# A change to a kernel

A Trainium2 kernel in Tile for eight cores. Each change is traced through the code before it is run; then its result is given, and at the end why.

## The inputs

From the reference program:

~~~python
D_MODEL = 1024
BATCH = 1
SEQ = 1024
DEPTH = 1
HEAD_DIM = 64
NSA_HEADS = 8
NSA_GROUPS = 2
NSA_REP = NSA_HEADS // NSA_GROUPS
CMP_BLOCK = 32
CMP_STRIDE = 16
CMP_HIDDEN = 256
SEL_BLOCK = 64
SEL_TOPK = 16
NSA_WINDOW = 512
NSA_QBLOCK = 128
SWA_HEADS = 8
SWA_KV_HEADS = 2
SWA_REP = SWA_HEADS // SWA_KV_HEADS
SWA_WINDOW = 128
SWA_QBLOCK = 128
D_FF = 4 * D_MODEL
NUM_BUCKETS = 32
MAX_DISTANCE = 1024
N_BIAS_HEADS = NSA_HEADS + SWA_HEADS
RMS_EPS = 1e-6
NSA_Q_DIM = NSA_HEADS * HEAD_DIM
NSA_KV_DIM = NSA_GROUPS * HEAD_DIM
SWA_Q_DIM = SWA_HEADS * HEAD_DIM
SWA_KV_DIM = SWA_KV_HEADS * HEAD_DIM
IN_SIZES = (NSA_Q_DIM,) + (NSA_KV_DIM,) * 6 + (3 * NSA_HEADS, SWA_Q_DIM, SWA_KV_DIM, SWA_KV_DIM, D_MODEL, D_MODEL)
IN_DIM = int(sum(IN_SIZES))
IN_OFFSETS = tuple(int(o) for o in np.cumsum(IN_SIZES)[:-1])
kernel_name = 'hybrid_nsa_swa_sink_gated_block'
_drawn_inputs = setup_float32
def setup_float32(seed: int = 0) -> dict:
    key = jax.random.key(0)
    ks = jax.random.split(key, 20)
    nrm = lambda k, shape, scale: jax.random.normal(k, shape, jnp.float32) * scale
    gain = lambda k: 1.0 + nrm(k, (DEPTH, D_MODEL), 0.05)
    cin = CMP_BLOCK * HEAD_DIM
    return {
        'x': nrm(ks[0], (BATCH, SEQ, D_MODEL), 1.0),
        'norm_mix_pre': gain(ks[1]),
        'norm_mix_post': gain(ks[2]),
        'norm_mlp_pre': gain(ks[3]),
        'norm_mlp_post': gain(ks[4]),
        'w_in': nrm(ks[5], (DEPTH, D_MODEL, IN_DIM), D_MODEL ** -0.5),
        'cmp_pos_k': nrm(ks[6], (DEPTH, CMP_BLOCK, HEAD_DIM), 0.5),
        'cmp_w1_k': nrm(ks[7], (DEPTH, cin, CMP_HIDDEN), cin ** -0.5),
        'cmp_w2_k': nrm(ks[8], (DEPTH, CMP_HIDDEN, HEAD_DIM), CMP_HIDDEN ** -0.5),
        'cmp_pos_v': nrm(ks[9], (DEPTH, CMP_BLOCK, HEAD_DIM), 0.5),
        'cmp_w1_v': nrm(ks[10], (DEPTH, cin, CMP_HIDDEN), cin ** -0.5),
        'cmp_w2_v': nrm(ks[11], (DEPTH, CMP_HIDDEN, HEAD_DIM), CMP_HIDDEN ** -0.5),
        'attn_sinks': nrm(ks[12], (DEPTH, SWA_HEADS), 0.5),
        'rel_bias': nrm(ks[13], (NUM_BUCKETS, N_BIAS_HEADS), 0.5),
        'w_up_nsa': nrm(ks[14], (DEPTH, NSA_Q_DIM, D_MODEL), NSA_Q_DIM ** -0.5),
        'w_up_swa': nrm(ks[15], (DEPTH, SWA_Q_DIM, D_MODEL), SWA_Q_DIM ** -0.5),
        'w_out': nrm(ks[16], (DEPTH, D_MODEL, D_MODEL), D_MODEL ** -0.5),
        'w_mlp_in': nrm(ks[17], (DEPTH, D_MODEL, D_FF), D_MODEL ** -0.5),
        'w_mlp_out': nrm(ks[18], (DEPTH, D_FF, D_MODEL), D_FF ** -0.5),
    }
def setup_float32(seed=0):
    import zlib
    import numpy as np
    out = dict(_drawn_inputs(seed))
    spreads = {}
    factors = {'attn_sinks': 8.0}
    for name, (base, spread) in spreads.items():
        noise = np.random.default_rng([zlib.crc32(name.encode()), seed]).standard_normal(out[name].shape)
        drawn = base * np.exp(spread * noise) if base else spread * noise
        out[name] = jnp.asarray(drawn.astype(out[name].dtype))
    for name, factor in factors.items():
        out[name] = (out[name] * factor).astype(out[name].dtype)
    return out
def setup_inputs():
    return {k: jnp.asarray(v).astype(jnp.bfloat16) for k, v in setup_float32(0).items()}
~~~

## The kernel

This version passes the check below. Parts that the changes do not touch are left out, as marked.

~~~python
import ml_dtypes
import numpy as np
from contextlib import ExitStack
import concourse.bass as bass
from concourse import mybir
from concourse.libnrt import (
    TRN2_NUM_CORES_PER_NODE,
    PhysicalAddress,
    get_dma_mask_from_physical,
    logical_to_physical_core_id,
)
BF = mybir.dt.bfloat16
F32 = mybir.dt.float32
ACT = mybir.ActivationFunctionType
ALU = mybir.AluOpType
AX = mybir.AxisListType
GROUPS = [list(range(8))]
EPS = 1e-6
MASKED = -1e30
DEN_MIN, DEN_MAX, BIAS_MAX = 1e-12, 1e20, 40.0
ALL_IN_RANGE = 128 * 32 + 32 * 16
GUARD_ENGINES = (mybir.EngineType.PE, mybir.EngineType.Activation, mybir.EngineType.DVE)
BRANCHES = ("win", "swa", "cmp", "slc")
OFF_Q, OFF_KV, OFF_GN, OFF_QS, OFF_GA, OFF_GB = 0, 512, 1280, 1304, 2072, 3096
BUCKET_STARTS = list(range(16)) + [16, 21, 27, 35, 46, 59, 77, 99, 128, 166, 216, 280, 363, 470, 609, 790]
def input_shard_spec():
    return {
        "x": (None, ("core_a", "core_b", "hbm"), None),
        "w_up_nsa": (None, None, "hbm"),
        "w_up_swa": (None, None, "hbm"),
        "w_out": (None, "hbm", None),
        "w_mlp_in": (None, None, "hbm"),
        "w_mlp_out": (None, "hbm", None),
    }
def bucket(d):
    return int(np.searchsorted(np.asarray(BUCKET_STARTS), d, side="right") - 1)
# ... lines 37 to 53 left out
def cmp_mask():
    n = np.arange(64)[:, None]
    i = np.arange(514)[None, :]
    return ((i >= 8 * n + 16) & (n < 63)).astype(ml_dtypes.bfloat16)
def bcast(ap, n):
    return ap.unsqueeze(len(ap.shape)).to_broadcast(list(ap.shape) + [n])
def core_of_rank(arm, rank):
    logical = arm.logical - arm.logical % 8 + rank
    return logical_to_physical_core_id(logical % TRN2_NUM_CORES_PER_NODE, arm.node_id_4 & 1, trn_type="TRN2")
def kernel(tc, ins, outs):
# ... lines 64 to 66 left out
    w_in_k = ins["w_in"][0].rearrange("(k p) c -> p k c", p=128)
    pid = nc.partition_id()
    rep = pid // 2
    half = pid % 2
# ... lines 71 to 78 left out
    with es:
# ... lines 80 to 85 left out
        dp = es.enter_context(tc.tile_pool(name="dp", bufs=1, space=bass.MemoryType.DRAM))
        e1 = ExitStack()
        bank = [e1.enter_context(tc.tile_pool(name="pbank", bufs=8, space=bass.MemoryType.PSUM))]
        def bank_tile(shape, dtype, name):
            return bank[0].tile(shape, dtype, name=name, tag="bank")
        def after(d, e):
            tc.add_manual_dep(d.ins, e.ins.name, mybir.DependencyInfo(mybir.DependencyClass.Sync, mybir.DependencyReason.DATA),
                              reason="keep the DMA queues short")
        class Exchange:
            def __init__(self, outs, sems):
                self.outs = [o[:] for o in outs]
                self.cm = tc.collective(replica_groups=GROUPS, shared_outs=self.outs, sems=sems)
                self.cc = self.cm.__enter__()
                self.free = list(self.cc.sems)
            def close(self):
                self.cm.__exit__(None, None, None)
            def gather(self, dst, src):
                sem = self.free.pop(0)
                inc = self.cc.remote_dma_broadcast_einops(dst, src, remote_sem=sem, repeat="R p f -> S p R f")
                self.cc.wait_inc(sem, inc, acquire=[dst])
            def scatter(self, dst, src):
                sem = self.free.pop(0)
                inc = self.cc.remote_dma_broadcast_einops(dst, src, remote_sem=sem, rearrange="R p S f -> S p R f")
                self.cc.wait_inc(sem, inc, acquire=[dst])
            def tell_entered(self, token):
                sem = self.free.pop(0)
                told = self.cc.remote_sem_update_broadcast(sem).ins
                self.told = (sem, told.remote_sem_inc(), token)
            def wait_entered(self):
                sem, inc, token = self.told
                self.cc.wait_inc(sem, inc, acquire=[token[:]])
            def swap_with_partner(self, dst, src):
                sem = self.free.pop(0)
                engines = set()
                for arm in tc.SwitchCoreId([mybir.EngineType.Pool], n=128):
                    me, peer = arm.pa.phys, core_of_rank(arm, arm.logical % 8 ^ 1)
                    mask = get_dma_mask_from_physical(me, peer)
                    to = PhysicalAddress.from_phys(peer)
                    self.cc.remote_dma(dst, src, remote_sem=sem, pid=to.pnc, routing_id=to.rid, dma_engine_mask=mask)
                    engines.add(bin(mask).count("1"))
                assert len(engines) == 1, engines
                self.cc.wait_inc(sem, engines.pop(), acquire=[dst])
            def send_to_rank0(self, dsts, srcs):
                def mask(arm, rank):
                    return get_dma_mask_from_physical(core_of_rank(arm, rank), core_of_rank(arm, 0))
# ... lines 131 to 141 left out
        u_all = cp.tile([128, 2, 8, 128], BF, name="u_all")
        uo, up_ = u_all[:, 0], u_all[:, 1]
        kvA = al.tile([128, 8, 520], BF, name="kvA")
        kvB = al.tile([128, 8, 520], BF, name="kvB")
        qr = al.tile([128, 8, 128], BF, name="qr")
        hr = al.tile([128, 8, 70], F32, name="hr")
        hT = al.tile([128, 8, 64], BF, name="hT")
        orT = cp.tile([128, 8, 256], BF, name="orT")
        first = Exchange([up_, kvA, kvB, qr, hr, hT, orT], 7)
        xt = cp.tile([128, 1024], BF, name="xt")
# ... lines 152 to 154 left out
        ident = cp.tile([128, 128], BF, name="ident")
        g_.dma_start(out=ident[:], in_=c_ident[:, :])
        gpre = al.tile([8, 128], BF, name="gpre")
        gpre2 = al.tile([8, 128], BF, name="gpre2")
        sy.dma_start(out=gpre[:], in_=ins["norm_mix_pre"][0].rearrange("(k p) -> k p", p=128))
        oh = al.tile([33, 2, 896], BF, name="oh")
        sy.dma_start(out=oh[:], in_=c_oh[bass.ds(half, 1)].rearrange("o b h c -> b (o h) c"))
        tab = al.tile([33, 16], BF, name="tab")
        v.memset(tab[32:33], MASKED)
        g_.dma_start(out=tab[0:32], in_=ins["rel_bias"][:, :])
        wA, wB = (al.tile([128, 8, 256], BF, name=nm) for nm in ("wA", "wB"))
        wQ = al.tile([128, 8, 512], BF, name="wQ")
# ... lines 167 to 170 left out
        wgn = al.tile([128, 8, 24], BF, name="wgn")
        later.append(sy.dma_start(out=wgn[:], in_=w_in_k[:, :, OFF_GN:OFF_GN + 24]))
        w1 = al.tile([128, 2, 2, 2, 256], BF, name="w1")
        pos = al.tile([32, 2, 2, 64], BF, name="pos")
        w2 = al.tile([128, 2, 2, 64], BF, name="w2")
        misc = al.tile([128, 644], BF, name="misc")
        flip, mask = misc[:, 0:128], misc[0:64, 128:642]
        later.append(sy.dma_start(out=misc[:], in_=c_misc[:, :]))
        def w1_dmas():
            for ty, nm in enumerate(("k", "v")):
                w1d = ins["cmp_w1_" + nm][0].rearrange("(m o d) h -> d m o h", m=4, d=64)
                for g in range(2):
                    sy.dma_start(out=w1[64 * g:64 * g + 64, ty].rearrange("d a i h -> d (a i) h").unsqueeze(2), in_=w1d[:, :, bass.ds(pid, 1), :])
        sinks = al.tile([128, 8], BF, name="sinks")
        lkv = [al.tile([128, 520], BF, name=f"lkv{i}") for i in range(2)]
        for loc in lkv:
            g_.memset(loc[:, 256:520], 1.0)
        hb = al.tile([128, 8, 70], F32, name="hb")
        g_.memset(hb[:, :, 63], 0.0)
        vc = al.tile([64, 132], BF, name="vc")
        g_.memset(vc[:], 1.0)
        qz = [[al.tile([128, 4, 2, 64], BF, name=f"q{i}{g}") for g in range(2)] for i in range(2)]
# ... lines 193 to 195 left out
        epst = cp.tile([128, 2], F32, name="epst")
        v.memset(epst[:, 0:1], EPS)
        v.memset(epst[:, 1:2], 4 * EPS)
        warm = cp.tile([128, 1], F32, name="warm")
        s.activation(warm[:], epst[:, 0:1], ACT.Sqrt)
        def rstd_of(ssq, scale, name, eps):
            r = cp.tile([128, 1], F32, name=name)
            s.activation(r[:], ssq[:], ACT.Sqrt, bias=eps, scale=scale)
            ri = cp.tile([128, 1], F32, name=name + "i")
            v.reciprocal(ri[:], r[:])
            return ri
        def square_sum(src, name):
            sq = cp.tile([128, 2], F32, name=name + "2")
            s.activation(junk[:, 0:512], src[:, 0:512], ACT.Square, accum_out=sq[:, 0:1])
            v.scalar_tensor_tensor(junk[:, 512:1024], src[:, 512:1024], 1.0, src[:, 512:1024], op0=ALU.mult, op1=ALU.mult, accum_out=sq[:, 1:2])
            sm = cp.tile([128, 1], F32, name=name)
            v.tensor_tensor(sm[:], sq[:, 0:1], sq[:, 1:2], op=ALU.add)
            return sm
        def scaled_rows(dst, src, r):
            v.tensor_scalar(dst[:, 0:640], src[:, 0:640], r[:], None, op0=ALU.mult)
            s.activation(dst[:, 640:1024], src[:, 640:1024], ACT.Copy, scale=r[:])
        def transposed_scaled(src, gcol, dst, cut=5):
            tps = []
            for lo, hi in ((0, cut), (cut, 8)):
                tp = bank_tile([128, 5, 128], BF, "tp")
                for k in range(lo, hi):
                    t.transpose(tp[:, k - lo, :], src[:, k * 128:(k + 1) * 128], ident[:])
                tps.append(tp)
            d = v.tensor_tensor(dst[:, 0:cut], tps[0][:, 0:cut], bcast(gT[:, gcol:gcol + cut], 128), op=ALU.mult)
            for k in range(cut, 8):
                s.activation(dst[:, k], tps[1][:, k - cut], ACT.Copy, scale=gT[:, gcol + k:gcol + k + 1])
            return d
        zero = cp.tile([128, 512], BF, name="zero")
        v.memset(zero[:], 0.0)
        def keep_warm(n):
            for _ in range(n):
                ps = bank_tile([128, 512], F32, "idle")
                t.matmul(ps[:], zero[:, 0:128], zero[:], start=True, stop=True)
        keep_warm(11)
        junk = cp.tile([128, 1024], BF, name="junk")
        rs0 = rstd_of(square_sum(xt, "ss"), 1.0 / 1024, "rs0", epst[:, 0:1])
        gT = cp.tile([128, 16], F32, name="gT")
        etm = al.tile([33, 4], BF, name="etm")
        v.tensor_copy(out=etm[:].unsqueeze(2), in_=tab[:].rearrange("b (a r) -> b a r", r=4)[:, :, bass.ds(rep, 1)])
        fps = []
        for hk in range(2):
# ... lines 242 to 244 left out
            t.matmul(fy[:, 192:384], etm[:, 2:4], oh[:, hk, 704:896], start=True, stop=True)
            fps.append((fx, fy))
        gp_ps = bank_tile([128, 16], BF, "gp_ps")
        t.transpose(gp_ps[:, 0:8], gpre[0:8, :], ident[0:8, 0:8])
        un = cp.tile([128, 1024], BF, name="un")
# ... lines 250 to 255 left out
        g_.dma_start(out=gpre2[:], in_=ins["norm_mlp_pre"][0].rearrange("(k p) -> k p", p=128))
        for ty, nm in enumerate(("k", "v")):
            g_.dma_start(out=pos[:, ty, 0, :], in_=ins["cmp_pos_" + nm][0])
            g_.dma_start(out=w2[:, ty], in_=ins["cmp_w2_" + nm][0].rearrange("(h p) d -> p h d", p=128))
        g_.dma_start(out=sinks[:], in_=ins["attn_sinks"][0].unsqueeze(0).to_broadcast([128, 8]))
        uu = (uo, up_)
        fsb = al.tile([2, 2, 896], BF, name="fsb")
# ... lines 263 to 266 left out
        fd = dp.tile([2, 2, 896], BF, name="fd")
        sy.dma_start(out=fd[:], in_=fsb[:])
        fda = fd[:]
        hank = al.tile([128, 2, 832], BF, name="hank")
        w1_dmas()
        for hk in range(2):
            skew = bass.AP(tensor=fda.tensor, offset=fda.offset + hk * 896, ap=[[1, 64], [1792, 2], [1, 832]])
            sy.dma_start(out=hank[64 * (1 - hk):64 * (1 - hk) + 64], in_=skew)
        sel = al.tile([128, 2, 8], BF, name="sel")
        for i in range(2):
            v.tensor_copy(out=sel[:, i].unsqueeze(2), in_=ident[:].rearrange("p (m c) -> p m c", c=8)[:, bass.ds(half * 8, 8), bass.ds(rep + 4 * i, 1)])
        s.activation(warm[:], epst[:, 0:1], ACT.Exp)
        def kv_banks():
            return [bank_tile([128, 2, 128], F32, "kvp") for _ in range(2)]
        def kv_matmuls(ps, w, q):
            for k in range(8):
                t.matmul(ps[0][:, q], w[:, k, 0:128], uu[q][:, k, :], start=(k == 0 and q == 0), stop=(k == 7), skip_group_check=True)
            for k in range(8):
                t.matmul(ps[1][:, q], uu[q][:, k, :], w[:, k, 128:256], start=(k == 0 and q == 0), stop=(k == 7), skip_group_check=True)
        def kv_out(ps, i, every):
            loc = lkv[i]
            s.activation(loc[:, 0:256].rearrange("p (t c) -> p t c", t=2), ps[0][:], ACT.Copy)
            d = v.tensor_copy(out=loc[:, 256:520].rearrange("p (t c) -> p t c", t=2)[:, :, 2:130], in_=ps[1][:])
            first.gather(every[:], loc[:])
            return d
        def q_matmuls(q):
            for k4 in range(2):
                for r in range(4):
                    wr = wQ[:].rearrange("p k (g r d) -> p k g r d", g=2, r=4)[:, :, :, r, :]
                    for k in range(4 * k4, 4 * k4 + 4):
                        for g in range(2):
                            t.matmul(qp[r % 2][64 * g:64 * g + 64, r // 2, q, :], wr[:, k, g], uu[q][:, k, :],
                                     start=(k == 0 and q == 0 and r < 2), stop=(k == 7), skip_group_check=True)
        psA = kv_banks()
        kv_matmuls(psA, wA, 0)
        pos_ps = bank_tile([128, 2, 32], BF, "pos_ps")
        def positions():
            for ty in range(2):
                v.tensor_copy(out=pos[:, ty, 1], in_=pos[:, ty, 0])
                t.transpose(pos_ps[:, ty], pos[:, ty].rearrange("o g d -> o (g d)"), ident[0:32, 0:32])
            posT = al.tile([128, 2, 32], F32, name="posT")
            v.tensor_copy(out=posT[:], in_=pos_ps[:])
            posc = al.tile([128, 2, 2, 2], F32, name="posc")
            v.tensor_copy(out=posc[:].rearrange("p y a i -> p y (a i)").unsqueeze(3), in_=posT[:].rearrange("p y (m o) -> p y m o", m=4)[:, :, :, bass.ds(pid, 1)])
            return posc
        qp = [bank_tile([128, 2, 2, 128], F32, "qp") for _ in range(2)]
        q_matmuls(0)
        kv_matmuls(psA, wA, 1)
        kv_out(psA, 0, kvA)
        qsrc = al.tile([128, 4, 2, 2, 64], BF, name="qsrc")
        q_matmuls(1)
        for r in range(4):
            src = qp[r % 2][:, r // 2].rearrange("p q (h j) -> p h q j", h=2)
            if r % 2 == 0:
                v.tensor_copy(out=qsrc[:, r], in_=src)
            else:
                s.activation(qsrc[:, r], src, ACT.Copy)
        first.scatter(qr[:], qsrc[:].rearrange("p r h q j -> p (r h) (q j)"))
        posc = positions()
        psB = kv_banks()
        for q in range(2):
            kv_matmuls(psB, wB, q)
        lastB = kv_out(psB, 1, kvB)
        def key_tile(hi, kt):
            return 2 * (kt // 2) + hi, (kt % 2) ^ hi
        def k_of(kvx, hi, kt):
            r, q = key_tile(hi, kt)
            return kvx[:, r, 128 * q:128 * q + 128]
        def v_of(kvx, hi, kt, g):
            r, q = key_tile(hi, kt)
            o = 256 + 132 * q + 1 + 65 * g
            return kvx[:, r, o:o + 65]
# ... lines 339 to 345 left out
        ebs = al.tile([128, 2, 512], BF, name="ebs")
        ebn = al.tile([128, 2, 320], BF, name="ebn")
        ebw = al.tile([128, 2, 128], BF, name="ebw")
# ... lines 349 to 356 left out
        gnt = al.tile([24, 2, 2, 64], BF, name="gnt")
        s.activation(gnt[:], gnp[:].rearrange("p q (h j) -> p h q j", h=2), ACT.Tanh, scale=0.5)
        def gates_for_heads():
            gtp = pac.tile([128, 2, 24], BF, name="gtp", tag="acc")
            for h in range(2):
                t.transpose(gtp[:, h, :], gnt[:, h].rearrange("p q j -> p (q j)"), ident[0:24, 0:24])
            for h in range(2):
                for g in range(2):
                    v.tensor_copy(out=hb[:, :, 64:70].rearrange("p (r h) (g b) -> p h g r b", h=2, g=2)[:, h, g],
                                  in_=gtp[:, h, :].rearrange("p (g r b) -> p g r b", g=2, r=4)[:, g])
        floor = al.tile([128, 4, 2, 4], F32, name="floor")
        g_.memset(floor[:], DEN_MIN)
        g_.tensor_scalar(floor[:, 2, :, 0], misc[:, 642:644][:, bass.ds(half, 1)].to_broadcast([128, 2]), -DEN_MIN, DEN_MIN, op0=ALU.mult, op1=ALU.add)
        ones = al.tile([128, 1], BF, name="ones")
        g_.memset(ones[:], 1.0)
        tok = al.tile([32, 16], BF, name="tok")
        tok2 = al.tile([32, 16], BF, name="tok2")
        tcnt = al.tile([32, 1], F32, name="tcnt")
        tcntb = al.tile([32, 1], BF, name="tcntb")
        def check_biases():
            v.tensor_scalar(tok[:], tab[0:32], BIAS_MAX, None, op0=ALU.is_le)
            v.scalar_tensor_tensor(tok2[:], tab[0:32], -BIAS_MAX, tok[:], op0=ALU.is_ge, op1=ALU.mult, accum_out=tcnt[:])
            v.tensor_copy(out=tcntb[:], in_=tcnt[:])
        dens = al.tile([128, 4, 2, 4], F32, name="dens")
        keep_warm(5)
        esink = al.tile([128, 8], F32, name="esink")
        s.activation(esink[:], sinks[:], ACT.Exp)
        qT = [[q[:].rearrange("p k q j -> p (k q j)") for q in qs] for qs in qz]
        def queries(i):
            q4 = qr[:].rearrange("p (k i) (q j) -> p k i q j", i=2, q=2)[:, :, i]
            for g in range(2):
                q = qz[i][g]
                p0 = slice(64 * g, 64 * g + 64)
                if i == 0:
                    v.tensor_copy(out=q[p0], in_=q4[p0])
                else:
                    for tl in range(2):
                        s.activation(q[p0, :, tl, :], q4[p0, :, 1 - tl, :], ACT.Copy)
        queries(0)
        xc = al.tile([128, 2, 2, 64], BF, name="xc")
        xp = al.tile([128, 2, 2, 2, 64], BF, name="xp")
        def compress_inputs():
            kca = kvA[:].rearrange("p (k i) f -> p k i f", i=2)[:, :, 0, 0:256].rearrange("p k (q m c) -> p k q m c", q=2, c=8)
            for i in range(2):
                for q in range(2):
                    v.tensor_copy(out=xc[:, 0, i].rearrange("p (k q n) -> p k q n", k=4, q=2)[:, :, q].unsqueeze(3),
                                  in_=kca[:, :, q, bass.ds(half * 8, 8), bass.ds(rep + 4 * i, 1)])
            vsel = psm.tile([128, 8, 2, 8], F32, name="vsel", tag="sm")
            for tt in range(8):
                r, q = key_tile(0, tt)
                t.matmul(vsel[:, tt].rearrange("p i n -> p (i n)"), kvA[:, r, 256 + 132 * q + 2:256 + 132 * q + 130],
                         sel[:].rearrange("p i n -> p (i n)"), start=(tt == 0), stop=True, skip_group_check=True)
            v.tensor_copy(out=xc[:, 1].rearrange("p i (t n) -> p t i n", t=8), in_=vsel[:])
            for ab in range(2):
                v.tensor_tensor(xp[:, ab].rearrange("p y i n -> p y i n")[:, :, :, 0:63], xc[:, :, :, ab:63 + ab], bcast(posc[:, :, ab], 63), op=ALU.add)
        def hidden_partials():
            hp = [psm.tile([128, 2, 2, 64], F32, name="hp", tag="sm") for g in range(2)]
            for ty in range(2):
                for ht in range(2):
                    for ab in range(2):
                        for i in range(2):
                            for g in range(2):
                                t.matmul(hp[g][:, ht, ty, 0:63], w1[64 * g:64 * g + 64, ty, ab, i, 128 * ht:128 * ht + 128],
                                         xp[64 * g:64 * g + 64, ab, ty, i, 0:63],
                                         start=(i == 0 and ht == 0 and ty == 0 and ab == 0), stop=(ab == 1 and i == 1), skip_group_check=True)
            for g in range(2):
                dst = hb[:, :, 0:63].rearrange("p (h y g) n -> p g h y n", y=2, g=2)[:, g]
                (s.copy if g else v.tensor_copy)(out=dst, in_=hp[g][:, :, :, 0:63])
            first.scatter(hr[:], hb[:])
        def hidden_gelu():
            h4 = al.tile([128, 4, 64], F32, name="h4")
            g_.tensor_tensor(h4[:], hr[:, 0:4, 0:64], hr[:, 4:8, 0:64], op=ALU.add)
            h2 = al.tile([128, 2, 64], F32, name="h2")
            g_.tensor_tensor(h2[:], h4[:, 0:2], h4[:, 2:4], op=ALU.add)
            hx = al.tile([128, 64], F32, name="hx")
            g_.tensor_tensor(hx[:], h2[:, 0], h2[:, 1], op=ALU.add)
            hq = al.tile([128, 64], F32, name="hq")
            g_.tensor_tensor(hq[:], hx[:], hx[:], op=ALU.mult)
            g_.tensor_scalar(hq[:], hq[:], 0.044715, 1.0, op0=ALU.mult, op1=ALU.add)
            g_.tensor_tensor(hq[:], hq[:], hx[:], op=ALU.mult)
            return hx, hq
        def hidden_out(hx, hq):
            ht_ = al.tile([128, 64], F32, name="ht_")
            s.activation(ht_[:], hq[:], ACT.Tanh, scale=0.7978845608028654)
            g_.tensor_scalar(ht_[:], ht_[:], 0.5, 0.5, op0=ALU.mult, op1=ALU.add)
            hg = al.tile([128, 64], BF, name="hg")
            g_.tensor_tensor(hg[:], ht_[:], hx[:], op=ALU.mult)
            first.gather(hT[:], hg[:])
        kcT = al.tile([128, 64], BF, name="kcT")
        def compressed_kv():
            kvc = pmm.tile([128, 2, 512], F32, name="kvc", tag="mm")
            for g in range(2):
                for ht in range(2):
                    t.matmul(kvc[64 * g:64 * g + 64, 0, 0:64], w2[:, 0, ht, :], hT[:, 4 * ht + g, :], start=(ht == 0), stop=(ht == 1), skip_group_check=True)
            for g in range(2):
                for ht in range(2):
                    t.matmul(kvc[0:64, 1, 64 * g:64 * g + 64], hT[:, 4 * ht + 2 + g, :], w2[:, 1, ht, :], start=(ht == 0 and g == 0), stop=(ht == 1), skip_group_check=True)
            v.tensor_copy(out=kcT[:], in_=kvc[:, 0, 0:64])
            v.tensor_copy(out=vc[:, 2:130], in_=kvc[0:64, 1, 0:128])
        bulk = []
        def load(dst, src, dep=None):
            d = sy.dma_start(out=dst, in_=src)
            for e in ([bulk[-2]] if len(bulk) >= 2 else []) + ([dep] if dep is not None else []):
                after(d, e)
            bulk.append(d)
        wG = [wp.tile([128, 8, 512], BF, name=f"wG{i}") for i in range(2)]
        for ab, o in ((1, OFF_GB), (0, OFF_GA)):
            for i in range(2):
                load(wG[ab][:, 4 * i:4 * i + 4], w_in_k[:, 4 * i:4 * i + 4, bass.ds(half * 512 + o, 512)], dep=lastB)
        wup = [None, None]
        for ab, nm in ((1, "w_up_swa"), (0, "w_up_nsa")):
            wt = wp.tile([128, 4, 512], BF, name=nm)
            wv = ins[nm][0].rearrange("(g r d) c -> g d r c", g=2, r=4)
            for g in range(2):
                load(wt[64 * g:64 * g + 64], wv[g])
            wup[ab] = wt
        wout = wp.tile([128, 4, 1024], BF, name="wout")
        wov = ins["w_out"][0].rearrange("(k p) c -> p k c", p=128)
        for i in range(2):
            load(wout[:, 2 * i:2 * i + 2], wov[:, 2 * i:2 * i + 2])
        gB = []
        for nm in ("norm_mix_post", "norm_mlp_post"):
            gb = wp.tile([128, 1024], BF, name="gB" + nm)
            load(gb[:], ins[nm][0].unsqueeze(0).to_broadcast([128, 1024]))
            gB.append(gb)
        w1v = ins["w_mlp_in"][0].rearrange("(k p) c -> p k c", p=128)
        w2v = ins["w_mlp_out"][0].rearrange("(k p) c -> p k c", p=128)
        wm1 = [wp.tile([128, 8, 512], BF, name=f"wm1_{i}") for i in range(4)]
        def load_wm1(pieces, dep=None):
            for n in pieces:
                i, k = n // 2, n % 2
                load(wm1[i][:, 4 * k:4 * k + 4], w1v[:, 4 * k:4 * k + 4, 512 * i:512 * i + 512], dep=dep)
        load_wm1(range(3))
        e1.close()
        e2 = ExitStack()
        pmm = e2.enter_context(tc.tile_pool(name="pmm", bufs=2, space=bass.MemoryType.PSUM, reuse_waits="tile"))
        pac = e2.enter_context(tc.tile_pool(name="pac", bufs=1, space=bass.MemoryType.PSUM, reuse_waits="tile"))
        psm = e2.enter_context(tc.tile_pool(name="psm", bufs=2, space=bass.MemoryType.PSUM, reuse_waits="tile"))
        gsel = al.tile([128, 3, 2, 4], F32, name="gsel")
        esel = al.tile([128, 2], F32, name="esel")
        def gate_values():
            for b in range(3):
                v.tensor_scalar(gsel[:, b], hr[:, :, 64:70].rearrange("p (k i) (g b) -> p g k i b", i=2, b=3)[:, :, :, 0, b], 0.5, 0.5, op0=ALU.mult, op1=ALU.add)
            v.tensor_copy(out=esel[:].unsqueeze(2), in_=esink[:].rearrange("p (g r) -> p g r", g=2)[:, :, bass.ds(rep, 1)])
        class Branch:
            def __init__(self, nm, gate, sink=False):
                self.nm, self.gate, self.sink = nm, gate, sink
                self.acc = None
                self.o = al.tile([128, 4, 2, 64], BF, name="o" + nm)
                self.den = dens[:, BRANCHES.index(nm)]
            def sums(self, sink_term=None):
                base = self.acc[:]
                dn = bass.AP(tensor=base.tensor, offset=base.offset, ap=[base.ap[0], [577, 2], [66, 4]])
                if self.sink:
                    v.tensor_tensor(self.den, dn, bcast(esel[:], 4) if sink_term is None else sink_term, op=ALU.add)
                else:
                    v.tensor_scalar(self.den, dn, 1e-30, None, op0=ALU.max)
            def normalize(self, cf=None):
                a4 = self.acc[:, :, 0:264].rearrange("p g (q c) -> p g q c", c=66)[:, :, :, 1:65]
                if cf is None:
                    cf = ap_.tile([128, 2, 4], F32, name="cf")[:]
                    v.reciprocal(cf, self.den)
                    if self.gate is not None:
                        v.tensor_tensor(cf, cf, gsel[:, self.gate], op=ALU.mult)
                v.tensor_tensor(self.o[:].rearrange("p q g d -> p g q d"), a4, bcast(cf, 64), op=ALU.mult)
            def finish(self):
                self.sums()
                self.normalize()
        class Step:
            rows = 128
            def __init__(self, br, kvx, hi, q, eb, bias, width, kts):
                self.br, self.kvx, self.hi, self.q, self.eb, self.bias = br, kvx, hi, q, eb, bias
                self.parts, off = [], 0
                for kt in kts:
                    j0, j1 = 64 * kt, min(512, 64 * kt + width)
                    self.parts.append((kt, j0, j1, off))
                    off += j1 - j0
                self.n = off
                self.first = kts[0] == 0
                self.last = kts[-1] == 7
            def scores(self):
                self.st = pmm.tile([128, 2, 512], F32, name="st", tag="mm")
                for kt, j0, j1, off in self.parts:
                    for g in range(2):
                        t.matmul(self.st[:, g, off:off + j1 - j0], k_of(self.kvx, self.hi, kt), self.q[g][:, j0:j1], start=True, stop=True)
            def full_scores(self, less=None):
                self.st = pmm.tile([128, 2, 512], F32, name="st", tag="mm")
# ... lines 544 to 556 left out
            def max_into(self, mx):
                for kt, j0, j1, off in self.parts:
                    w = mx[:, :, j0:j1]
                    v.tensor_tensor(w, w, self.st[:, :, off:off + j1 - j0], op=ALU.max)
            def full_exp(self):
                self.pt = ap_.tile([128, 2, 512], BF, name="pt")
                s.activation(self.pt[:, :, 0:self.n], self.st[:, :, 0:self.n], ACT.Exp, scale=0.125)
            def exp(self):
                n = self.n
                self.pt = ap_.tile([128, 2, 512], BF, name="pt")
                s.activation(self.pt[:, :, 0:n], self.st[:, :, 0:n], ACT.Exp, scale=0.125)
                for kt, j0, j1, off in self.parts:
                    w = self.pt[:, :, off:off + j1 - j0]
                    v.tensor_tensor(w, w, self.eb[:, :, 0:j1 - j0], op=ALU.mult)
            def products(self):
                if self.first:
                    self.br.acc = pac.tile([128, 2, 512], F32, name="acc", tag="acc")
                pieces = [(g, qt, kt, off - j0, max(j0, 128 * qt), min(j1, 128 * qt + 128))
                          for kt, j0, j1, off in self.parts for g in range(2) for qt in range(4)]
                pieces = sorted((p for p in pieces if p[4] < p[5]), key=lambda p: p[4] - p[5])
                for g, qt, kt, o, a, b in pieces:
                    t.matmul(self.br.acc[a - 128 * qt:b - 128 * qt, g, 66 * qt + g:66 * qt + g + 65], self.pt[:, g, o + a:o + b],
                             v_of(self.kvx, self.hi, kt, g), start=(kt == 0 and qt == 0), stop=(kt == 7), skip_group_check=True)
        pc = al.tile([64, 2, 512], BF, name="pc")
        class CmpStep:
            last = True
            rows = 64
            def __init__(self, br, q):
                self.br, self.q = br, q
            def scores(self):
                self.st = pmm.tile([64, 2, 512], F32, name="stc", tag="mm")
                for g in range(2):
                    t.matmul(self.st[:, g, :], kcT[:], self.q[g], start=True, stop=True)
            def full_scores(self, less=None):
                self.st = pmm.tile([64, 2, 512], F32, name="stc", tag="mm")
                for g in range(2):
                    t.matmul(self.st[:, g, :], kcT[:], self.q[g], start=True, stop=True, skip_group_check=True)
                    t.matmul(self.st[:, g, :], ident[0:64, 0:64], away[:], start=False, stop=True, skip_group_check=True)
                    if less is not None:
                        for qt in range(4):
                            t.matmul(self.st[:, g, 128 * qt:128 * qt + 128], less[:, g, qt, 0:64], ident[:], start=False, stop=True, skip_group_check=True)
            def max_into(self, mx):
                v.tensor_tensor(mx[0:64], mx[0:64], self.st[:], op=ALU.max)
            def full_exp(self):
                self.pt = pc
                s.activation(self.pt[:], self.st[:], ACT.Exp, scale=0.125)
            def exp(self):
                self.pt = pc
                for g in range(2):
                    s.activation(self.pt[:, g], self.st[:, g], ACT.Exp, scale=0.125)
                    v.tensor_tensor(self.pt[:, g, :], self.pt[:, g, :], mask[:, bass.ds(half, 512)], op=ALU.mult)
            def products(self):
                self.br.acc = pmm.tile([128, 2, 512], F32, name="accc", tag="mm")
                for g in range(2):
                    for qt in range(4):
                        t.matmul(self.br.acc[:, g, 66 * qt + g:66 * qt + g + 65], self.pt[:, g, 128 * qt:128 * qt + 128], vc[:, 1 + 65 * g:66 + 65 * g],
                                 start=(qt == 0), stop=True, skip_group_check=True)
        def evacuate(ps, w, k4, engine_copy):
            engine_copy(out=oS[:, k4, 0, w].rearrange("p k q j -> p k (q j)"), in_=ps)
        def for_odd_cores(w):
            for q in range(2):
                v.tensor_copy(out=oS[:, :, 1, w, q, :], in_=oS[:, :, 0, w, 1 - q, :])
        def transposed(dst, qts, os_, first_, last):
            for i, o in enumerate(os_):
                for n, qt in enumerate(qts):
                    t.matmul(dst[:, n, :], o[:, qt].rearrange("p g d -> p (g d)"), ident[:], start=(first_ and i == 0 and n == 0),
                             stop=(last and i == len(os_) - 1), skip_group_check=True)
        def swa_out():
            ps = pmm.tile([128, 4, 128], F32, name="ops", tag="mm")
            transposed(ps, range(4), [swa.o], True, True)
            evacuate(ps[:], 0, slice(0, 4), v.tensor_copy)
            for_odd_cores(0)
        def nsa_banks():
            return pmm.tile([128, 2, 128], F32, name="opsa", tag="mm"), pac.tile([128, 2, 128], F32, name="opsb", tag="acc")
        def nsa_transposed(ps, os_, first_, last):
            for h in range(2):
                transposed(ps[h], (2 * h, 2 * h + 1), os_, first_, last)
        def nsa_out(ps, second_copy):
            evacuate(ps[0][:], 1, slice(0, 2), v.tensor_copy)
            evacuate(ps[1][:], 1, slice(2, 4), second_copy)
            for_odd_cores(1)
        def guarded_softmax(br, steps):
# ... lines 639 to 644 left out
            row = ap_.tile([128, 2, 4], F32, name="row")
            for g in range(2):
                tp = psm.tile([128, 4, 128], BF, name="tpx", tag="sm")
# ... lines 648 to 653 left out
            some = ap_.tile([128, 2, 4], F32, name="some")
            v.tensor_scalar(some[:], row[:], MASKED, None, op0=ALU.is_gt)
            neg = ap_.tile([128, 2, 4], BF, name="neg")
# ... lines 657 to 664 left out
            if br.sink:
                sk = ap_.tile([128, 2, 4], F32, name="sk")
# ... lines 667 to 676 left out
        gts = [cp.tile([128, 4, 256], BF, name=f"gt{ab}") for ab in range(2)]
        def gate_work(chunks):
            if True:
                for ab, c2 in chunks:
                    gp = psm.tile([128, 2, 256], F32, name="gp", tag="sm")
                    for ct in range(2):
                        for k in range(8):
                            c = 2 * c2 + ct
                            t.matmul(gp[:, ct, :].rearrange("p (q j) -> p q j", q=2), wG[ab][:, k, 128 * c:128 * c + 128], u_all[:, :, k, :],
                                     start=(k == 0 and ct == 0), stop=(k == 7), skip_group_check=True)
                            if k % 2 == 1:
                                if True:
                                    if (ct, k) == (1, 7):
                                        ready.append((gts[ab][:, 2 * c2:2 * c2 + 2], gp))
                                    yield
        filler = gate_work(((1, 0), (1, 1), (0, 0)))
        ready = []
        def gate_tanh():
            while ready:
                dst, gp = ready.pop()
                s.activation(dst, gp[:], ACT.Tanh, scale=0.5)
        def fill(n):
            for _ in range(n):
                next(filler, None)
        oS = al.tile([128, 4, 2, 2, 2, 64], BF, name="oS")
        hcell = []
        idle_ps = []
        def idle(n):
            if not idle_ps:
                idle_ps.append(psm.tile([128, 512], F32, name="idle", tag="sm"))
            for _ in range(n):
                t.matmul(idle_ps[0][:], zero[:, 0:128], zero[:], start=True, stop=True)
        hooks = {
            0: lambda: (compress_inputs(), gates_for_heads(), idle(1)),
            1: lambda: (idle(6), hidden_partials()),
            2: lambda: (queries(1), check_biases()),
            4: lambda: (hcell.extend(hidden_gelu()), gate_values()),
            5: lambda: hidden_out(*hcell),
            10: compressed_kv,
        }
        steps[0].scores()
        for i, st in enumerate(steps):
            if i + 1 < len(steps):
                steps[i + 1].scores()
            st.exp()
            gate_tanh()
            if i in hooks:
                hooks[i]()
            if i:
                steps[i - 1].products()
                if steps[i - 1].last and steps[i - 1].br is not slc:
                    steps[i - 1].br.finish()
            if i >= 1 and st is not steps[-1]:
                fill(2 if i < 8 else 1)
            if i == 8:
                swa_out()
        steps[-1].products()
        slc.sums()
        cmpr.sums()
        rc = ap_.tile([128, 2, 2, 4], F32, name="rc")
        v.reciprocal(rc[:], dens[:, 2:4])
        fine = al.tile([128, 32], F32, name="fine")
        cnt = al.tile([128, 1], F32, name="cnt")
        cntb = al.tile([128, 1], BF, name="cntb")
# ... lines 741 to 744 left out
        slc.normalize(rc[:, 1])
        v.tensor_copy(out=cntb[:], in_=cnt[:])
        cmpr.normalize(rc[:, 0])
        fill(6)
        total = psm.tile([1, 1], F32, name="total", tag="sm")
        t.matmul(total[:], cntb[:], ones[:], start=True, stop=False)
        t.matmul(total[:], tcntb[:], ones[0:32], start=False, stop=True)
        count = al.tile([1, 1], mybir.dt.int32, name="count")
        v.tensor_copy(out=count[:], in_=total[:])
        ops = nsa_banks()
        nsa_transposed(ops, [win.o, slc.o], True, False)
        gate_tanh()
        nsa_transposed(ops, [cmpr.o], False, True)
        nsa_out(ops, s.copy)
        in_range = nc.values_load(count[0:1, 0:1], engines=GUARD_ENGINES)
        def last_gates():
            for _ in gate_work(((0, 1),)):
                pass
            gate_tanh()
        with tc.If(in_range == ALL_IN_RANGE, preferred_fallthrough_block=True) as safe:
            last_gates()
            ps = psm.tile([128, 512], F32, name="idle", tag="sm")
            for _ in range(7):
                t.matmul(ps[:], zero[:, 0:128], zero[:], start=True, stop=True)
        with safe.Else():
            last_gates()
            v.tensor_scalar(hank[:], hank[:], 8.0, None, op0=ALU.mult)
            away = al.tile([64, 512], BF, name="away")
            v.tensor_scalar(away[:], mask[:, bass.ds(half, 512)], 1.0, -8 * MASKED, op0=ALU.subtract, op1=ALU.mult)
            sink8 = al.tile([128, 2], F32, name="sink8")
            v.tensor_scalar(sink8[:].unsqueeze(2), sinks[:].rearrange("p (g r) -> p g r", g=2)[:, :, bass.ds(rep, 1)], 8.0, None, op0=ALU.mult)
            for br in (win, swa, slc, cmpr):
                guarded_softmax(br, [st for st in steps if st.br is br])
# ... lines 778 to 785 left out
        bank[0] = es.enter_context(tc.tile_pool(name="pbank2", bufs=8, space=bass.MemoryType.PSUM, reuse_waits="tile"))
        second_in = {nm: cp.tile(sh, BF, name=nm) for nm, sh in (("zrcv", [128, 2, 512]), ("u2_1", [128, 8, 128]), ("frcv", [128, 2, 512]))}
        entered = [cp.tile([128, 1], BF, name=f"entered{i}") for i in range(2)]
# ... lines 789 to 793 left out
        wm2 = [m2p.tile([128, 4, 1024], BF, name=f"wm2_{i}") for i in range(4)]
        def load_wm2(pieces, dep):
            for n in pieces:
                i, k = n // 2, n % 2
                load(wm2[i][:, 2 * k:2 * k + 2], w2v[:, 4 * i + 2 * k:4 * i + 2 * k + 2, :], dep=dep)
        fin = [m2p.tile([128, 8, 256], BF, name=f"fin{c}") for c in range(4)]
        second = Exchange(list(second_in.values()) + [entered[0]], 4)
        second.tell_entered(entered[0])
        ysw = cp.tile([128, 4, 256], BF, name="ysw")
        yT = cp.tile([128, 4, 256], BF, name="yT")
        for ab in (1, 0):
            orx = orT[:, :, 128 * (1 - ab):128 * (1 - ab) + 128]
            y1 = (yT, ysw)[ab]
# ... lines 807 to 818 left out
        def pair_sum(matmuls, nm, columns, early):
            part = [bank_tile([128, 512], F32, nm + "p") for _ in range(2)]
            snd = cp.tile([128, 2, 512], BF, name=nm + "snd")
# ... lines 822 to 829 left out
            def add_partner():
                for ps, c in zip(own, columns):
                    t.matmul(ps[:], ident[:], rcv[:, c], start=False, stop=True)
                    yield
# ... lines 834 to 844 left out
        def normed(ps, nm, products=()):
            nonlocal rz_i
            sq = cp.tile([128, len(ps)], F32, name=nm + "sq")
            for n, part in enumerate(ps):
                s.activation(junk[:, 0:part.shape[1]], part[:], ACT.Square, accum_out=sq[:, n:n + 1])
                if n < len(products):
                    products[n]()
            sm = cp.tile([128, 1], F32, name=nm + "sm")
            rz_i = v.tensor_reduce(sm[:], sq[:], axis=AX.X, op=ALU.add)
            return sm
        def z_part(ps, q, columns, last):
            for k in range(4):
                t.matmul(ps[:], yT[:, k, 128 * q:128 * q + 128], wout[:, k, columns], start=(k == 0), stop=(last and k == 3))
        z = pair_sum(z_part, "z", (slice(0, 512), slice(512, 1024)), False)
        zg = cp.tile([128, 1024], BF, name="zg")
        lo, hi = slice(0, 512), slice(512, 1024)
        products = [lambda: v.tensor_tensor(zg[:, hi], z[1][:], gB[0][:, hi], op=ALU.mult),
                    lambda: v.tensor_tensor(zg[:, lo], z[0][:], gB[0][:, lo], op=ALU.mult)]
        rz = rstd_of(normed(z, "nz", products), 1.0 / 1024, "rz", epst[:, 1:2])
        keep_warm(11)
        load_wm1((6, 7), rz_i)
        load_wm2(range(8), rz_i)
        h1 = cp.tile([128, 1024], BF, name="h1")
# ... lines 868 to 870 left out
        u2 = [cp.tile([128, 8, 128], BF, name="u2_0"), second_in["u2_1"]]
        transposed_scaled(h1, 8, u2[0])
        second.swap_with_partner(u2[1][:], u2[0][:])
        v2 = cp.tile([128, 1], F32, name="v2")
        v.tensor_scalar(v2[:], square_sum(h1, "ss2")[:], 1.0 / 1024, EPS, op0=ALU.mult, op1=ALU.add)
        eps2 = cp.tile([128, 1], F32, name="eps2")
# ... lines 877 to 879 left out
        hid = m2p.tile([128, 16, 2, 128], BF, name="hid")
        for q, i in [(0, 0), (0, 1), (1, 0), (1, 1), (0, 2), (1, 2), (0, 3), (1, 3)]:
# ... lines 882 to 885 left out
            rl = bp.tile([128, 4, 128], BF, name="rl")
            s.activation(rl[:], ps[:], ACT.Relu)
            v.tensor_tensor(hid[:, 4 * i:4 * i + 4, q], rl[:], rl[:], op=ALU.mult)
        def f_part(ps, q, columns, last):
            for k in range(16):
                t.matmul(ps[:], hid[:, k, q, :], wm2[k // 4][:, k % 4, columns], start=(k == 0), stop=(last and k == 15))
        fg = cp.tile([128, 1024], F32, name="fg")
        fsq = cp.tile([128, 3], F32, name="fsq")
        scaled_f = []
        def f_ready(ps, c):
            n = len(scaled_f)
            s.activation(junk[:, 0:c.stop - c.start], ps[:], ACT.Square, accum_out=fsq[:, n:n + 1])
            scaled_f.append(lambda: v.tensor_tensor(fg[:, c], ps[:], gB[1][:, c], op=ALU.mult))
            if c.stop < 1024:
                scaled_f[-1]()
# ... lines 901 to 905 left out
        fsm = cp.tile([128, 1], F32, name="fsm")
# ... lines 907 to 909 left out
        ho = cp.tile([128, 1024], BF, name="ho")
        for c in range(4):
            cs = slice(256 * c, 256 * c + 256)
            v.scalar_tensor_tensor(ho[:, cs], fg[:, cs], rf[:], h1[:, cs], op0=ALU.mult, op1=ALU.add)
        third.send_to_rank0(fin, [ho[:, 256 * c:256 * c + 256] for c in range(4)])
        third.wait_entered()
        third.close()
        ov = out.rearrange("(r j h) d -> h j r d", r=8, h=2)
        for c in range(4):
            for h in range(2):
                s.dma_start(out=ov[h, :, 0, 256 * c:256 * c + 256], in_=ho[64 * h:64 * h + 64, 256 * c:256 * c + 256])
        for c in range(4):
            for h in range(2):
                sy.dma_start(out=ov[h, :, 1:8, 256 * c:256 * c + 256], in_=fin[c][64 * h:64 * h + 64, 1:8])
~~~

## The check

Each version is built for the chip and then run in the instruction-level simulator with its race detector on. The run must end, and the outputs must be finite and agree with the reference within bounds. A version can fail by a data race, a semaphore race, a deadlock, NaN or inf, wrong values, a read of memory that it has not written, or a refusal by the build. The simulator fills memory that was never written with NaN and refuses most reads of bytes that still belong to an earlier tile. Tile gives a tile its slot at its first write; tiles of one tag take their slots in the order in which the code first writes them, while other ready work may be reordered; a deadlock over slots is found when the kernel is built.

## Change 1, to the kernel above

~~~diff
--- before.py
+++ after.py
@@ -300,6 +300,7 @@
         psA = kv_banks()
         kv_matmuls(psA, wA, 0)
         pos_ps = bank_tile([128, 2, 32], BF, "pos_ps")
+        posc_i = None
         def positions():
             for ty in range(2):
                 v.tensor_copy(out=pos[:, ty, 1], in_=pos[:, ty, 0])
@@ -307,7 +308,8 @@
             posT = al.tile([128, 2, 32], F32, name="posT")
             v.tensor_copy(out=posT[:], in_=pos_ps[:])
             posc = al.tile([128, 2, 2, 2], F32, name="posc")
-            v.tensor_copy(out=posc[:].rearrange("p y a i -> p y (a i)").unsqueeze(3), in_=posT[:].rearrange("p y (m o) -> p y m o", m=4)[:, :, :, bass.ds(pid, 1)])
+            nonlocal posc_i
+            posc_i = v.tensor_copy(out=posc[:].rearrange("p y a i -> p y (a i)").unsqueeze(3), in_=posT[:].rearrange("p y (m o) -> p y m o", m=4)[:, :, :, bass.ds(pid, 1)])
             return posc
         qp = [bank_tile([128, 2, 2, 128], F32, "qp") for _ in range(2)]
         q_matmuls(0)
@@ -406,22 +408,22 @@
                 r, q = key_tile(0, tt)
                 t.matmul(vsel[:, tt].rearrange("p i n -> p (i n)"), kvA[:, r, 256 + 132 * q + 2:256 + 132 * q + 130],
                          sel[:].rearrange("p i n -> p (i n)"), start=(tt == 0), stop=True, skip_group_check=True)
+            gates_for_heads()
             v.tensor_copy(out=xc[:, 1].rearrange("p i (t n) -> p t i n", t=8), in_=vsel[:])
             for ab in range(2):
                 v.tensor_tensor(xp[:, ab].rearrange("p y i n -> p y i n")[:, :, :, 0:63], xc[:, :, :, ab:63 + ab], bcast(posc[:, :, ab], 63), op=ALU.add)
         def hidden_partials():
-            hp = [psm.tile([128, 2, 2, 64], F32, name="hp", tag="sm") for g in range(2)]
+            hp = pac.tile([128, 2, 2, 2, 128], F32, name="hp", tag="acc")
             for ty in range(2):
                 for ht in range(2):
                     for ab in range(2):
                         for i in range(2):
                             for g in range(2):
-                                t.matmul(hp[g][:, ht, ty, 0:63], w1[64 * g:64 * g + 64, ty, ab, i, 128 * ht:128 * ht + 128],
+                                t.matmul(hp[:, g, ht, ty, 0:63], w1[64 * g:64 * g + 64, ty, ab, i, 128 * ht:128 * ht + 128],
                                          xp[64 * g:64 * g + 64, ab, ty, i, 0:63],
                                          start=(i == 0 and ht == 0 and ty == 0 and ab == 0), stop=(ab == 1 and i == 1), skip_group_check=True)
             for g in range(2):
-                dst = hb[:, :, 0:63].rearrange("p (h y g) n -> p g h y n", y=2, g=2)[:, g]
-                (s.copy if g else v.tensor_copy)(out=dst, in_=hp[g][:, :, :, 0:63])
+                v.tensor_copy(out=hb[:, :, 0:63].rearrange("p (h y g) n -> p g h y n", y=2, g=2)[:, g], in_=hp[:, g, :, :, 0:63])
             first.scatter(hr[:], hb[:])
         def hidden_gelu():
             h4 = al.tile([128, 4, 64], F32, name="h4")
@@ -462,7 +464,7 @@
         wG = [wp.tile([128, 8, 512], BF, name=f"wG{i}") for i in range(2)]
         for ab, o in ((1, OFF_GB), (0, OFF_GA)):
             for i in range(2):
-                load(wG[ab][:, 4 * i:4 * i + 4], w_in_k[:, 4 * i:4 * i + 4, bass.ds(half * 512 + o, 512)], dep=lastB)
+                load(wG[ab][:, 4 * i:4 * i + 4], w_in_k[:, 4 * i:4 * i + 4, bass.ds(half * 512 + o, 512)], dep=posc_i if ab else lastB)
         wup = [None, None]
         for ab, nm in ((1, "w_up_swa"), (0, "w_up_nsa")):
             wt = wp.tile([128, 4, 512], BF, name=nm)
@@ -700,20 +702,15 @@
                 next(filler, None)
         oS = al.tile([128, 4, 2, 2, 2, 64], BF, name="oS")
         hcell = []
-        idle_ps = []
-        def idle(n):
-            if not idle_ps:
-                idle_ps.append(psm.tile([128, 512], F32, name="idle", tag="sm"))
-            for _ in range(n):
-                t.matmul(idle_ps[0][:], zero[:, 0:128], zero[:], start=True, stop=True)
         hooks = {
-            0: lambda: (compress_inputs(), gates_for_heads(), idle(1)),
-            1: lambda: (idle(6), hidden_partials()),
+            0: lambda: compress_inputs(),
+            1: lambda: (fill(8), hidden_partials(), gate_tanh(), fill(3)),
             2: lambda: (queries(1), check_biases()),
             4: lambda: (hcell.extend(hidden_gelu()), gate_values()),
             5: lambda: hidden_out(*hcell),
             10: compressed_kv,
         }
+        FILL = (0, 0, 0, 1, 0, 1, 1, 0, 1, 0, 1, 0, 0)
         steps[0].scores()
         for i, st in enumerate(steps):
             if i + 1 < len(steps):
@@ -727,7 +724,7 @@
                 if steps[i - 1].last and steps[i - 1].br is not slc:
                     steps[i - 1].br.finish()
             if i >= 1 and st is not steps[-1]:
-                fill(2 if i < 8 else 1)
+                fill(FILL[i])
             if i == 8:
                 swa_out()
         steps[-1].products()
@@ -915,9 +912,9 @@
         third.wait_entered()
         third.close()
         ov = out.rearrange("(r j h) d -> h j r d", r=8, h=2)
-        for c in range(4):
+        for n in range(2):
             for h in range(2):
-                s.dma_start(out=ov[h, :, 0, 256 * c:256 * c + 256], in_=ho[64 * h:64 * h + 64, 256 * c:256 * c + 256])
+                s.dma_start(out=ov[h, :, 0, 512 * n:512 * n + 512], in_=ho[64 * h:64 * h + 64, 512 * n:512 * n + 512])
         for c in range(4):
             for h in range(2):
                 sy.dma_start(out=ov[h, :, 1:8, 256 * c:256 * c + 256], in_=fin[c][64 * h:64 * h + 64, 1:8])
~~~

### Trace

1. The hunks, in order.
- `posc_i = None`, then `nonlocal posc_i`: the second DVE copy in `positions()` is kept as a handle.
- `compress_inputs`: `gates_for_heads()` moves between the `vsel` matmuls and the `vsel` copy. It uses `gtp`, tag "acc".
- `hidden_partials`: two `hp` tiles of psm tag "sm" become one [128,2,2,2,128] F32 tile of pac tag "acc". Both evacuations are on VectorE.
- `load(wG[ab]...)`: the dependency is `posc_i` for ab=1 and `lastB` for ab=0.
- `idle` and its tile go. Hook 0 loses `idle(1)`. Hook 1 becomes `fill(8), hidden_partials(), gate_tanh(), fill(3)`. The table `FILL` appears.
- The loop calls `fill(FILL[i])`.
- Row-0 output DMAs: four column pieces become two of 512.

2. Is `posc_i` set before its use? `posc_i = None` is a local of `kernel`, because `with` opens no scope, and `nonlocal` stands before the assignment. `posc = positions()` runs before `psB` and long before the `wG` loads. For ab=1 the handle is therefore a real VectorE instruction, and `after` takes `e.ins.name`.

Could the wait form a cycle? The copy needs `posT`, hence the transposes of `pos`, whose loads are on the gpsimd queue. Nothing there needs `wG[1]`. No cycle arises.

3. `gates_for_heads()` inside `compress_inputs`. The name is defined earlier, and `pac` exists before hook 0 runs. The transposes read `gnt`, which the earlier Tanh writes. `gtp` is drained into `hb[:, :, 64:70]` by four VectorE copies, which need neither the `vsel` copy nor `xp`. The VectorE order is the `kca` copies, then `gtp` copies, then the `vsel` copy. The preceding `vsel` matmuls need `kvA` and `sel`, both produced earlier. This closes.

4. Shape and banks of `hp`. Each partition holds 2·2·2·128·4 = 4096 bytes, the same as `acc` [128,2,512] F32. Index g steps 512 floats, which is 2048 bytes, so g=0 is bank 0 and g=1 is bank 1. PSUM use stays pmm 4, pac 2, psm 2: eight banks.

The matmuls take `w1[64*g:...]`, so g chooses the row tile. Do two row tiles meet in one bank? No: each g has its own bank, and the Trainium skill's PSUM page names the collision only within one bank and quadrant.

Accumulation: `start` is true at ty=ht=ab=i=0 once for each g. It clears that g's bank. Later (ht,ty) columns are first met with clear bits and overwrite; the next three (ab,i) terms add. The last pair, ty=1, ht=1, lands at floats 384..446 of the bank, inside 512.

Evacuation: `hp[:, g, :, :, 0:63]` is [128,2,2,63]; the destination is (h,y,n), also 2,2,63. Each copy has one PSUM input.

5. Slot order of "acc", one buffer. First writes run `gtp` (i=0), `hp` (hook 1), then `acc` from `steps[0].products()` at i=1, after the hook. No branch accumulator is live in hook 1. `hp` waits for the `gtp` copies, and `acc` waits for both `hp` copies. Neither set needs a later accumulator. No deadlock follows.

6. Slots of "sm", two buffers: `vsel`, then gp for chunk (1,0), then gp for (1,1). `vsel` is released by its copy. The first gp is released by the Tanh from `gate_tanh()` in hook 1. `fill(8)` needs `wG[1]`, whose loads depend on step 2's copy. This closes as well.

7. How many times does the filler advance? Per chunk, ct has 2 values and the yield is at odd k, so 2·4 = 8 yields. Three chunks need 24 `next` calls before the last `ready.append`, which precedes the yield at (ct,k)=(1,7).

Number of steps: hook 10 is `compressed_kv`, which writes `kcT`, and the scores of step 11 are emitted before that hook in trip 10. The compressed step must have index 12 or more. It is last, as `steps[-1].products()` then `cmpr.sums()` shows. `FILL` has 13 entries, so N is 13 or 14.

The earlier rule with N=13: trips 1..7 give 14, trips 8..11 give 4, and `fill(6)` makes 24. That is an exact match with 24.

8. The new count. `FILL` has ones at 3, 5, 6, 8, 10: five in all. Hook 1 gives 8 + 3 = 11. First trips: 0 at i=0, 11 at i=1, 0 at i=2. Middle: 12 after i=3, 13 after i=5, 14 after i=6. Last: 15 after i=8, 16 after i=10, 0 more from i=11 and i=12. The second chunk is complete at 16. The unchanged `fill(6)` then makes 22.

At 22, chunk (0,0) has done ct=0 entirely and ct=1 only for k=0..3. Two advances are missing, k=4..7, together with `ready.append((gts[0][:, 0:2], gp))`.

9. Does another line finish it? The `gate_tanh()` between the two `nsa_transposed` calls finds `ready` empty of this chunk. `last_gates()` builds a fresh `gate_work(((0, 1),))`, which writes only `gts[0][:, 2:4]`. `filler` is advanced only in `fill`, among the printed lines. Lines 741 to 744 are left out and could hold another call; the exact 24 of step 7 speaks against that, while the even 16 at the loop's end leaves it possible.

So `gts[0][:, 0:2]`, 512 elements per partition, has no writer in the printed code. The tile does get its slot through the write of columns 2:4. The consumer, in left-out lines 807 to 818, would read the missing half for ab=0.

10. The other places. Nothing printed still calls `idle`. The row-0 DMAs cover columns 0..511 and 512..1023 for h=0,1, and `ho` is written in full before them by the four `scalar_tensor_tensor` pieces. Those DMAs are sound.

11. Weighing. The moved PSUM tile, the new dependency and the slot orders hold. The fill budget falls two advances short of 24 on every schedule, leaving half of one gate tensor unwritten before the gated up-projection reads it. The first failure forecast is a read of never-written memory. The doubt is a possible unprinted `fill`.

Verdict before the run: it reads memory that it has not written, or goes out of bounds (chance of passing: 36 in 100).

### Result

The version read memory that it had not written, or went out of bounds.

~~~text
concourse.bass_interp.WorkerFailure: Worker process crashed during simulation: 1 (exit code 1), 2 (exit code 1), 3 (exit code 1), 4 (exit code 1), 5 (exit code 1), 6 (exit code 1), 8 (exit code 1)
Worker 1 raised RuntimeError: Attempt to read data for sbuf tensor gt0_733 (id: 86) accessed memory that's uninitialized
(The other workers' errors are in this exception's `raised`, and on stderr.)
~~~

## Trying a fix

Steps 8 and 9 found this: the message's `gt0_733` is `gts[0]`, whose columns 0:2 never join `ready` because the filler stops at 22 of 24 advances. The repair must supply two more before the `gate_tanh()` between the transposes; `fill(6)` becomes `fill(8)`, leaving the changed loop schedule intact.

~~~diff
--- before.py
+++ after.py
@@ -743,5 +743,5 @@
         v.tensor_copy(out=cntb[:], in_=cnt[:])
         cmpr.normalize(rc[:, 0])
-        fill(6)
+        fill(8)
         total = psm.tile([1, 1], F32, name="total", tag="sm")
         t.matmul(total[:], cntb[:], ones[:], start=True, stop=False)
~~~

Now 11 + 5 + 8 = 24, so chunk (0,0) finishes and its Tanh writes columns 0:2; `last_gates()` writes 2:4. The order of first writes under tag "sm" stays the same: that gp still precedes `total`, and the earlier gp tiles are drained in the loop. Surplus advances are harmless. The remaining risk is a later fault hidden by the crash, such as a race from the moved `hp` or the row-0 DMAs; both traced sound. Chance of passing: 90 in 100.

The patched version passed the check.

The run confirms that two more advances are enough, and the patched version was not run on a chip. The patch cures the fault: the Tanh now writes the missing columns. It keeps every hunk of the change and the `FILL` table, and puts four more matmuls before `total`. By the same count, two more ones in `FILL`, at indices that the loop uses, would mend it too.

## Why change 1 failed

The deciding rule, that a read must follow a write, comes from the message; the counts come from the code. Before the change, 14 + 4 + 6 = 24 calls protected these lines if there are 13 steps. The list of steps is not printed, and 14 steps would give 25.

A chip would be harmed too (not run): one half of the NSA gate would be whatever those bytes last held, so the output would be wrong.

The trace in hindsight. Steps 7 to 9 decided it, and their counts hold. One detail is false: step 1 calls the kept `posc` copy the second DVE copy in `positions()`, but it is the last, the third written and, since the first stands in a loop of two, the fourth to run. Nothing in the forecast rests on it.

Step 9 rested on left-out lines twice: a possible extra `fill` in lines 741 to 744, and the consumer in lines 807 to 818. The message settles that no hidden call completed the chunk and that some line reads it, and the patched version passed with the two advances added. The message does not print the reading instruction.

To carry over. When a change moves or thins the advances of a generator that interleaves work into a loop, add up, for each piece, the advances made before the last call that can drain it ahead of its first reader, and compare them with the advances needed to finish that piece.
